# A change to a kernel

A Trainium2 kernel in raw Bass. Each change is traced through the code before it is run; then its result is given, and at the end why.

## The inputs

From the reference program:

~~~python
D_MODEL = 1024
BATCH = 1
SEQ = 512
DEPTH = 2
GRID_W = 64
CTX_LEN = 256
EPS = 1e-6
RET_HEADS = 8
RET_DV = D_MODEL // RET_HEADS
RET_DK = RET_DV // 2
RET_CHUNK = 128
ROPE_BASE = 10000.0
CONF_WIDTH = D_MODEL // 2
CONF_TAPS = 31
HY_WIDTH = D_MODEL // 2
HY_ORDER = 2
HY_SHORT_TAPS = 3
HY_BANDS = 16
HY_EMB = 2 * HY_BANDS + 1
HY_HIDDEN = 64
HY_DECAY_SHORT_PCT = 0.3
HY_DECAY_LONG_PCT = 1.5
HY_DECAY_TARGET = 1e-2
PEER_HEADS = 8
PEER_NKEYS = 128
PEER_EXPERTS = PEER_NKEYS * PEER_NKEYS
PEER_DKEY = D_MODEL // PEER_HEADS
PEER_TOPK = 16
PEER_TOKEN_BLOCK = 128
N_BRANCH = 3
OFF_Q = 0
OFF_K = OFF_Q + RET_HEADS * RET_DK
OFF_V = OFF_K + RET_HEADS * RET_DK
OFF_G = OFF_V + RET_HEADS * RET_DV
OFF_CONF = OFF_G + RET_HEADS * RET_DV
OFF_HY = OFF_CONF + 2 * CONF_WIDTH
OFF_GATE = OFF_HY + (HY_ORDER + 1) * HY_WIDTH
IN_COLS = OFF_GATE + N_BRANCH * D_MODEL
kernel_name = "hybrid_retention_conformer_hyena_peer_dit"
~~~

The reference program's inputs, by name, type and shape:

~~~text
x: float32 [1, 512, 1024]
c: float32 [1, 1024]
ctx: float32 [1, 256, 1024]
c_ctx: float32 [1024]
ada_w: float32 [2, 1024, 6144]
ada_b: float32 [2, 6144]
norm1_g: float32 [2, 1024]
norm2_g: float32 [2, 1024]
w_in: float32 [2, 1024, 8704]
ret_decay_logit: float32 [2, 2, 8]
ret_gn_g: float32 [2, 1024]
w_br_ret: float32 [2, 1024, 1024]
conf_dw_w: float32 [2, 31, 512]
conf_dw_b: float32 [2, 512]
conf_ln_g: float32 [2, 512]
conf_ln_b: float32 [2, 512]
w_br_conf: float32 [2, 512, 1024]
hy_short_w: float32 [2, 3, 1536]
hy_short_b: float32 [2, 1536]
hy_w1: float32 [2, 33, 64]
hy_b1: float32 [2, 64]
hy_freq: float32 [2, 64]
hy_w2: float32 [2, 64, 64]
hy_b2: float32 [2, 64]
hy_w3: float32 [2, 64, 2048]
hy_b3: float32 [2, 2048]
hy_bias: float32 [2, 2, 512]
w_br_hy: float32 [2, 512, 1024]
w_out: float32 [2, 1024, 1024]
peer_wq: float32 [2, 1024, 1024]
peer_keys: float32 [2, 8, 2, 128, 64]
peer_u: float32 [2, 16384, 1024]
peer_v: float32 [2, 16384, 1024]
final_g: float32 [1024]
~~~

## The kernel

This version passes the check below. Parts that the changes do not touch are left out, as marked.

~~~python
import math
from contextlib import ExitStack
import numpy as np
import concourse.bass as bass
from concourse import mybir
F32 = mybir.dt.float32
U32 = mybir.dt.uint32
F32R = mybir.dt.float32r
BF16 = mybir.dt.bfloat16
ALU = mybir.AluOpType
ACT = mybir.ActivationFunctionType
AX = mybir.AxisListType
ds = bass.ds
P = 128
D = 1024
KC = D // P
SEQ, CTX = 512, 256
DEPTH = 2
EPS = 1e-6
GRID_W = 64
HEADS, DK, DV = 8, 64, 128
# ... lines 22 to 25 left out
NK = 128
TOPK = 16
NMIX, NQ = 92, 8
LOW = -3.0e38
# ... lines 30 to 38 left out
        self.sem = stack.enter_context(nc.semaphore(name))
        self.base = 0
    def at(self, n):
        return n + self.base
    def add(self, n):
        self.base += n
def build(nc, xT, cT, ctxT, final_g, ada, mix, peer_u, peer_uv, peer_rows, peer_v, par, hw1, hw2, hw3, keys, k_mats, k_rope,
          k_dec, k_decc, k_feat_x, k_feat_c, k_win_x, k_win_c, k_dft_x, k_dft_c, out):
    stack = ExitStack()
    with stack:
        M0 = -(-(14208 + NPAR + 267) // 8) * 8
# ... lines 50 to 52 left out
        ps = stack.enter_context(nc.psum_tensor("psum", [P, 8, 512], F32))
        spec_d = nc.dram_tensor("spec_scratch", (2, 2, P, 4 * 2 * 512), F32, kind="Internal").ap()
# ... lines 55 to 60 stand in the diff
        loaded = [new(f"weights_loaded_{k}") for k in range(4)]
        blocks_done = new("blocks_done")
        bank_free = new("bank_free")
# ... lines 64 to 66 left out
        pe_a, pe_b = new("pe_first"), new("pe_second")
# ... lines 68 to 81 left out
        rows_out, columns_done = new("ada_rows_out"), new("ada_columns_done")
        root_ready = new("root_ready")
        gates_in = [new("gates_loaded_0"), new("gates_loaded_1")]
        rows_in = [new(f"expert_rows_loaded_{k}") for k in range(6)]
        gate_stored = [new("gate_half_stored_0"), new("gate_half_stored_1")]
# ... lines 87 to 94 stand in the diff
        ctx_rows_in = [new(f"ctx_rows_loaded_{k}") for k in range(6)]
        short_begun = new("short_filter_begun")
# ... lines 97 to 100 left out
        keys_in = new("keys_loaded")
# ... lines 102 to 106 left out
        def area(at, *shape):
            n = int(np.prod(shape))
            v = flat(at, n)
            if len(shape) == 2:
                v = v.rearrange("p (a b) -> p a b", b=shape[1])
            if len(shape) == 3:
                v = v.rearrange("p (a b c) -> p a b c", b=shape[1], c=shape[2])
            return v
        T_OF = {"X": SEQ, "C": CTX}
# ... lines 116 to 119 left out
        ring = area(9216, 4, 1024)
# ... lines 121 to 133 left out
        SEG = {"X": 0, "C": 1}
        def par_of(name):
            a, n = PCOL[name]
            return pars[:, a:a + n]
        runs = []
# ... lines 139 to 150 stand in the diff
        place = [0]
        def v_block(l, i):
            return peer_uv[l * NK * P + i * P:l * NK * P + (i + 1) * P, D:2 * D]
        def block_of(entry):
            kind, l, n = entry
            if kind == "peer":
                return peer_u[l, n % 2] if n < 2 else v_block(l, n % 2)
            return tables[kind][l, n]
        def load_ahead(eng, n):
            at, j = place[0] + 4, 0
            ahead = order[at:at + n]
            while j < len(ahead):
# ... lines 163 to 166 left out
                if kind != "peer" and whole > 4:
                    with eng.Fori(0, whole // 4) as i:
                        for k in range(4):
                            eng.wait_ge(blocks_done.sem, blocks_done.at(4 * i + (j + k + 1)))
                            eng.dma_start(ring[:, k, :], tables[kind][l, ds(4 * i + (first + k), 1)].rearrange("o p n -> p (o n)"))\
                               .then_inc(loaded[k].sem, 16)
                else:
                    for k in range(whole):
                        eng.wait_ge(blocks_done.sem, blocks_done.at(j + k + 1))
                        eng.dma_start(ring[:, k, :], block_of(ahead[j + k])).then_inc(loaded[k].sem, 16)
# ... lines 177 to 192 left out
        def split_tensor(name, at, *shape):
# ... lines 194 to 210 left out
        def act_round_block(act, hi2, j, n, k):
            act.wait_ge(loaded[k % 4].sem, loaded[k % 4].at(4 * j + (16 * (k // 4) + 16)))
            act.wait_ge(blocks_done.sem, blocks_done.at(j + (k - 1)))
            act.activation(hi2[:, k % 2, :], ring[:, k % 4, :], ACT.Copy).then_inc(block_hi.sem, 1)
# ... lines 215 to 230 left out
        def skewed_after_norm(n, prepare, finish):
            for j in range(n):
                if 2 < j + 1 < n:
                    prepare(4 * ((j + 1) // 4), (j + 1) % 4)
                finish(j // 4, j % 4)
        def pe_split_block(pe, hi2, first, n0, j, k, x, T):
            pe.wait_ge(block_lo.sem, block_lo.at(j + (n0 + k + 1)))
            pe.wait_ge(bank_free.sem, bank_free.at(j + (first + k + 1)))
            for kc in range(KC):
                c = slice(kc * P, (kc + 1) * P)
                last = pe_products(pe, ps[:, k, 0:T], (hi2[:, k % 2, c], ring_lo[:, k, c]),
                                   (x[0][:, kc, :], x[1][:, kc, :]), kc == 0, kc == KC - 1)
            last.then_inc(blocks_done.sem, 1)
# ... lines 244 to 247 left out
        def pe_linear_after_norm(pe, hi2, n, x, T):
            for j in range(2, n):
                pe_split_block(pe, hi2, 0, 0, 4 * (j // 4), j % 4, x, T)
# ... lines 251 to 276 left out
        def gather_ctx(pool, kind, first, end):
            late = P - LATE_ROWS[kind]
            table = peer_v if kind == "adds" else peer_rows
            for q in range(first, end):
                to, landed, _ = ctx_place(kind, q)
# ... lines 282 to 321 left out
        def load_filter_features(dma, s):
            T = T_OF[s]
            k_feat = k_feat_x if s == "X" else k_feat_c
            dma.dma_start(area(M0 + 36096 + (512 if s == "C" else 0), T)[0:EMB, :], k_feat).then_inc(filter_in[0].sem, 16)
# ... lines 326 to 328 left out
        DFT_AT = {"X": M0 + 16512, "C": M0 + 20608}
        def load_filter_tables(dma, s):
            nt = T_OF[s] // P
            k_win, k_dft = (k_win_x, k_dft_x) if s == "X" else (k_win_c, k_dft_c)
            dma.dma_start(area(WIN_AT[s], nt * 1024), k_win).then_inc(filter_in[1].sem, 16)
# ... lines 334 to 339 stand in the diff
        def pe_ada_half(pe, h):
            pair = 2 * (h % 2)
            for k in (pair, pair + 1):
                pe.wait_ge(loaded[k].sem, loaded[k].at(16 * (h // 2) + 16))
            if h >= 2:
                pe.wait_ge(rows_out.sem, rows_out.at(h - 1))
            for kc in range(KC):
                q = kc % 4
# ... lines 348 to 372 stand in the diff
            ada_begun.add(1)
            streamed(48, 0)
# ... lines 375 to 424 left out
                sp.dma_start(res_flat["C"], ctxT).then_inc(consts_in.sem, 16)
                sp.dma_start(res_flat["X"], xT).then_inc(consts_in.sem, 16)
                sp.dma_start(fin_g, final_g).then_inc(consts_in.sem, 16)
            @block.vector
            def _(dve):
                dve.memset(eps, EPS)
                dve.memset(lt[:, 0, :], 0.0).then_inc(bank_free.sem, 4)
        def stage_filters(l, seqs):
            with_ada = l == 0
# ... lines 434 to 465 left out
                def _(sp):
                    if with_ada:
                        load_ahead(sp, 48)
                        sp.wait_ge(consts_in.sem, consts_in.at(48))
                    else:
                        sp.dma_start(ctx_id, ctx_ids_d[1]).then_inc(ctx_in.sem, 16)
                        sp.dma_start(ctx_gate, ctx_gates_d[1]).then_inc(ctx_in.sem, 16)
                @block.gpsimd
                def _(pool):
                    for s in seqs:
                        pool.wait_ge(table_kept.sem, table_kept.at(turn_of[s] + 2 * nt[s]))
                        for o in range(2):
                            pool.dma_start(spec_d[SEG[s], o, :, 0:nt[s] * 1024], flat(a + 3072 + nt[s] * 1024 * o, nt[s] * 1024))\
                                .then_inc(spec_stored.sem, 16)
# ... lines 480 to 741 left out
        def stage_norm(s, norm, dst, rs):
            T = T_OF[s]
            with nc.Block() as block:
                @block.scalar
                def _(act):
                    for kc in range(KC):
                        act.activation(dst[:, kc, :], res[s][:, kc, :], ACT.Square).then_inc(act_a.sem, 1)
                    act.wait_ge(pe_a.sem, pe_a.at(1))
                    act.activation(rs, ps[:, 7, 0:T], ACT.Sqrt, bias=eps).then_inc(root_ready.sem, 1)
                    for kc in range(KC):
                        act.wait_ge(dve_a.sem, dve_a.at(kc + 1))
                        if norm < 2:
                            act.activation(dst[:, kc, :], dst[:, kc, :], ACT.Identity,
                                           scale=amp[:, 2 * norm + SEG[s], kc:kc + 1],
                                           bias=mod[:, 24 * norm + kc, SEG[s]:SEG[s] + 1])
                        else:
                            act.activation(dst[:, kc, :], dst[:, kc, :], ACT.Copy, scale=fin_g[:, kc:kc + 1])
                @block.tensor
                def _(pe):
                    for kc in range(KC):
                        pe.wait_ge(act_a.sem, act_a.at(kc + 1))
                        last = pe.matmul(ps[:, 7, 0:T], mean_d, dst[:, kc, :], start=kc == 0, stop=kc == KC - 1)
                    last.then_inc(pe_a.sem, 1)
                @block.vector
                def _(dve):
                    dve.wait_ge(root_ready.sem, root_ready.at(1))
                    dve.reciprocal(rs, rs)
                    dve.drain()
                    for kc in range(KC):
                        dve.tensor_tensor(dst[:, kc, :], res[s][:, kc, :], rs, ALU.mult).then_inc(dve_a.sem, 1)
            act_a.add(KC)
# ... lines 773 to 782 stand in the diff
                        for t in range(2):
                            sp.dma_start(ctx_ids_d[t], ctx_ids[t]).then_inc(store_done.sem, 16)
                            sp.dma_start(ctx_gates_d[t], ctx_gates[t]).then_inc(store_done.sem, 16)
                        sp.wait_ge(store_done.sem, store_done.at(64))
                if beside:
                    @block.gpsimd
                    def _(pool):
                        gather_ctx(pool, beside, 0, FIRST_ROWS + 3)
                        if after_filters:
                            pool.wait_ge(spec_stored.sem, spec_stored.at(0))
                        gather_ctx(pool, beside, FIRST_ROWS + 3, FIRST_ROWS + 6)
                @block.scalar
                def _(act):
                    for kc in range(KC):
                        act.activation(dst[:, kc, :], res[s][:, kc, :], ACT.Square).then_inc(chunk_summed.sem, 1)
                    for k in range(2):
                        act_round_block(act, hi2, 0, 0, k)
                    act.wait_ge(pe_a.sem, pe_a.at(1))
                    act.activation(rs, ps[:, 7, 0:T], ACT.Sqrt, bias=eps).then_inc(root_ready.sem, 1)
# ... lines 802 to 902 left out
        def stage_project(s, m, full, beside=None):
            T, nt = m["T"], m["nt"]
            n_qk = 8 if full else 4
            total = 44 if full else 12
# ... lines 907 to 917 left out
                def _(sp):
                    if beside == "dots":
                        sp.dma_start(ctx_rows_d[0], ctx_turned).then_inc(store_done.sem, 16)
                    load_ahead(sp, total)
# ... lines 922 to 924 left out
                    def _(pool):
                        late = P - LATE_ROWS[beside]
                        gather_ctx(pool, beside, FIRST_ROWS + 6, late)
                        pool.wait_ge(bank_free.sem, bank_free.at(32 + 4))
                        gather_ctx(pool, beside, late, P)
# ... lines 930 to 1067 left out
        def stage_retention(s, m):
# ... lines 1069 to 1082 left out
            rs = area(a + 640, T)
# ... lines 1084 to 1103 left out
            with nc.Block() as block:
                @block.sync
                def _(sp):
                    sp.dma_start(lag, k_dec).then_inc(lag_in.sem, 16)
                    if s == "X":
                        sp.dma_start(cos, k_rope[0]).then_inc(rope_in.sem, 16)
                        sp.dma_start(sin, k_rope[1]).then_inc(rope_in.sem, 16)
                    sp.dma_start(decc.rearrange("p a b -> p (a b)"), k_decc).then_inc(consts_in.sem, 16)
# ... lines 1112 to 1165 left out
                def _(pe):
                    def score(i):
# ... lines 1168 to 1173 left out
                        for h in range(2):
                            rows = slice(DK * h, DK * h + DK)
# ... lines 1176 to 1347 left out
        def stage_conformer(s, m):
# ... lines 1349 to 1351 left out
            tmp, sq, rs = area(a + 6144, 4, T), area(a + 8192, 4, T), area(a + 10240, T)
# ... lines 1353 to 1363 left out
                def _(sp):
                    sp.dma_start(m["fwd"].rearrange("p a b c -> p (a b c)"), m["k_dft"][0]).then_inc(consts_in.sem, 16)
                    load_ahead(sp, 16)
# ... lines 1367 to 1464 left out
        def stage_hyena(s, m):
# ... lines 1466 to 1480 left out
            def half(u):
# ... lines 1482 to 1506 left out
                def _(sp):
                    sp.dma_start(m["hp_flat"][:, 0:nt * 1024], spec_d[SEG[s], 0, :, 0:nt * 1024]).then_inc(gates_in[0].sem, 16)
                    sp.dma_start(inv.rearrange("p a b c -> p (a b c)"), k_dft[1]).then_inc(consts_in.sem, 16)
                    sp.dma_start(spec[1][0], spec_d[SEG[s], 1, :, 0:2048]).then_inc(gates_in[1].sem, 16)
                    if ne > 1:
                        sp.wait_ge(spectrum_read.sem, spectrum_read.at(1))
                        sp.dma_start(spec[1][1], spec_d[SEG[s], 1, :, 2048:4096]).then_inc(gates_in[0].sem, 16)
# ... lines 1514 to 1630 left out
        def stage_merge_out(s, m):
# ... lines 1632 to 1640 left out
            with nc.Block() as block:
                @block.sync
                def _(sp):
                    load_ahead(sp, OUT + 8)
# ... lines 1645 to 1716 left out
                def _(dve):
# ... lines 1718 to 1732 left out
                    def add_out(k):
                        dve.wait_ge(blocks_done.sem, blocks_done.at(OUT + k + 1))
                        x = res_flat[s][:, T * k:T * k + T]
                        dve.scalar_tensor_tensor(x, ps[:, k % 4, 0:T], mod[:, 16 + k, SEG[s]:SEG[s] + 1], x, ALU.mult, ALU.add)\
                           .then_inc(bank_free.sem, 1)
# ... lines 1738 to 1764 left out
            block_lo.add(OUT + 8)
            streamed(OUT + 8, OUT + 8)
# ... lines 1767 to 1789 stand in the diff
            streamed(8, 8)
        def mixer(l, s):
            m = both[s]
            beside = None if s == "C" else "dots" if l < DEPTH - 1 else "adds"
# ... lines 1794 to 1806 left out
        ht = {"X": area(M0, KC, SEQ), "C": area(M0 + 4096, KC, CTX)}
        gate_half = [area(M0 + 12288 + 8192 * h, NK, 64) for h in range(2)]
# ... lines 1809 to 1814 stand in the diff
        TD_OF = [TD if l != HALVED else TD - P // 2 for l in range(DEPTH)]
        row_id = [area(7808 + 128 * g, P).bitcast(U32) for g in range(2)]
        gate_in = area(7552, P)
        ctx_ids = [area(M0 + 19576, P).bitcast(U32), ctx_id]
# ... lines 1819 to 1821 left out
        half_ids, half_gates = area(M0 + 38160, P).bitcast(U32), area(M0 + 38312, P)
        half_ids_in, half_gates_in = area(8000, P // 2).bitcast(U32), area(8064, P // 2)
# ... lines 1824 to 1826 left out
        def stage_select(l, s, with_ada):
            T = T_OF[s]
            dense = DENSE if s == "X" else 0
# ... lines 1830 to 1838 stand in the diff
            half_f = area(small + 2304, 2, 8, TOPK)
            picked = area(small + 2560, 3, 128)
            row_f = area(small + 2944, 128)
            total = area(small + 3328, 8)
# ... lines 1843 to 1859 left out
            halved = s == "X" and l == HALVED
            two = s == "X" and l != HALVED
            TE = TD_OF[l]
            twice = area(M0 + 4096, KC, 2, P // 2)
            def chunks_of(t):
                return CHUNKS // 2 if halved and t == dense - 1 else CHUNKS
            def last_exponent(n):
                return 27 if n < dense else chunks_of(n - 1) - 1
# ... lines 1868 to 1898 stand in the diff
                        last.then_inc(pe_a.sem, 1)
                    def turn(t):
# ... lines 1901 to 1904 left out
                    def gates(t, n):
# ... lines 1906 to 1909 left out
                        for q in range(4):
                            last = pe.matmul(ps[:, n % 2, q * P:(q + 1) * P], hot_j[n % 3][:, q, :], hot_i[n % 3][:, q, :],
# ... lines 1912 to 1924 stand in the diff
                            turn(n - 1)
                        if n + 1 < nt:
                            scores(n + 1, 0)
                        if n > dense and n + 1 < nt:
                            scores(n + 1, 1)
                        if n <= dense:
                            for k in range(chunks_of(n - 1)):
# ... lines 1932 to 1941 stand in the diff
                    if halved:
                        pe.wait_ge(twice_ready.sem, twice_ready.at(1))
                        for kc in range(KC):
                            pe.transpose(ps[:, 4 + kc // 4, (kc % 4) * P:(kc % 4 + 1) * P],
                                         twice[:, kc].rearrange("p a b -> p (a b)"), ident)
                @block.scalar
# ... lines 1948 to 1954 stand in the diff
                        act.wait_ge(dve_c.sem, dve_c.at(n + 1))
                        act.activation(best, best, ACT.Exp).then_inc(act_a.sem, 1)
# ... lines 1957 to 1964 left out
                    def store(t, half):
                        act.wait_ge(act_b.sem, act_b.at(CHUNKS * t + 16 * half + 16))
# ... lines 1967 to 1969 left out
                        act.dma_start(gate_d[:, :, at:at + 64].rearrange("i p t -> p i t"), gate_half[half]).then_inc(gate_stored[half].sem, 16)
                    def keep(t, n):
                        half, at = n // 16, 4 * (n % 16)
                        if at == 0:
                            act.wait_ge(gate_stored[half].sem, gate_stored[half].at(16 * t))
# ... lines 1975 to 1988 stand in the diff
                            continue
                        act.wait_ge(turned.sem, turned.at(n))
                        for k in range(chunks_of(n - 1)):
                            weigh(n - 1, k)
                            if k > 0:
# ... lines 1994 to 2001 stand in the diff
                                act.activation(h_hi[:, :, 0:TE % P], ht["X"][:, :, TE - TE % P:TE], ACT.Copy).then_inc(tokens_rounded.sem, 1)
                            if k == last_exponent(n):
                                exponentials(n)
                                if n + 1 < nt:
# ... lines 2006 to 2011 stand in the diff
                        if t < 0 or t >= dense:
                            return
                        if t == dense - 1:
                            first, end = (min(chunks_of(t), -(-3 * n * chunks_of(t) // (2 * CHUNKS))) for n in (first, end))
                        for n in range(first, end):
# ... lines 2017 to 2026 left out
                            if not both_16(n):
# ... lines 2028 to 2041 stand in the diff
                                hots(o, 1, 2)
# ... lines 2043 to 2049 left out
                        for h in range(8):
                            for r in range(2):
                                dve.max(top[:, h, r, 8:16], sc2[:, h, r, :])
                            if h % 4 == 3:
                                hots(o, 10 + h // 4, 11 + h // 4)
                        dve.drain()
                        for h in range(8):
                            for r in range(2):
# ... lines 2058 to 2063 stand in the diff
                                          top[:, :, 1, 0:3].unsqueeze(3).broadcast_to([P, 8, 3, TOPK - 4]), ALU.add)
                        dve.drain()
                        hots(o, 15, 16)
                        dve.tensor_copy(top_halves, top_u.rearrange("p h r a -> p r h a"))
# ... lines 2068 to 2085 left out
                                dve.tensor_tensor(h_lo[:, kc, TE % P:TE], ht["X"][:, kc, 0:TE - TE % P],
                                                  h_hi[:, kc, TE % P:TE].bitcast(F32), ALU.subtract)
                            if halved:
                                dve.wait_ge(tokens_rounded.sem, tokens_rounded.at(KC + 1))
                                dve.tensor_tensor(h_lo[:, :, 0:TE % P], ht["X"][:, :, TE - TE % P:TE], h_hi[:, :, 0:TE % P].bitcast(F32),
                                                  ALU.subtract)
# ... lines 2092 to 2119 left out
                        listed = top_halves.rearrange("p r h a -> p (r h) a").unsqueeze(2).broadcast_to([P, 16, TOPK, TOPK])
# ... lines 2121 to 2145 left out
                    for n in range(dense):
                        pick(n)
                        weights(picked[:, 2, :].rearrange("p (h k) -> p h k", k=TOPK)).then_inc(dve_a.sem, 1)
                        if halved and n == dense - 1:
# ... lines 2150 to 2152 left out
                            dve.tensor_scalar(half_ids, row_f, float(l * NK * P), None, ALU.add).then_inc(half_picked.sem, 1)
# ... lines 2154 to 2169 left out
                    if halved:
                        dve.wait_ge(pe_b.sem, pe_b.at(sum(chunks_of(t) for t in range(dense))))
                        for r in range(2):
                            last = dve.tensor_copy(twice[:, :, r, :], ht["X"][:, :, TE:TD])
                        last.then_inc(twice_ready.sem, 1)
                        dve.tensor_tensor(fold, ident[:, 0:P // 2], ident[:, P // 2:P], ALU.add)
                        dve.wait_ge(half_in.sem, half_in.at(64))
                        dve.tensor_copy(row_ids[:, :, 2], half_ids_in)
                        dve.tensor_copy(slot_gate(l)[:, :, 2], half_gates_in)
                    if two:
# ... lines 2180 to 2186 stand in the diff
                tokens_rounded.add(KC + 1 if halved else KC)
            if halved:
                twice_ready.add(1)
            chunks = sum(chunks_of(t) for t in range(dense))
            for half, c in enumerate(gate_stored):
                c.add(16 * (dense - (1 if halved and half else 0)))
# ... lines 2193 to 2203 stand in the diff
            turned.add(dense)
            dve_a.add(dense)
            dve_c.add(nt)
            if with_ada:
# ... lines 2208 to 2221 left out
        rows = [area(M0 + 2048 * q, 2 * D) for q in range(6)]
# ... lines 2223 to 2229 left out
        query_split = {s: (split_tensor("q_hi" + s, M0 + 6144, KC, T_OF[s]), split_tensor("q_lo" + s, at, KC, T_OF[s]),
                           split_tensor("q_ring_hi" + s, M0 + 10240, 2, 1024)) for s, at in (("X", M0 + 12288), ("C", M0 + 8192))}
        def stage_experts(l):
            halved = l == HALVED
# ... lines 2234 to 2255 left out
            with nc.Block() as block:
# ... lines 2257 to 2290 left out
                def _(pool):
                    for q in range(NK * 3 // 2 if halved else NK * 2):
                        if q >= NBUF:
                            pool.wait_ge(rows_free.sem, rows_free.at(q - NBUF + 1))
                        at = ids[:, q:q + 1] if halved else row_id[q % 2][:, q // 2:q // 2 + 1]
                        pool.indirect_dma_start(rows[q % NBUF], None, peer_uv, bass.IndirectOffsetOnAxis(ap=at, axis=0))\
                            .then_inc(rows_in[q % NBUF].sem, 16)
# ... lines 2298 to 2387 left out
                def _(dve):
# ... lines 2389 to 2396 left out
                    def weigh(b, k):
                        if k % 2 == 0:
                            half = (k // 2) % 2
# ... lines 2400 to 2464 left out
        def stage_merge_experts(l):
# ... lines 2466 to 2468 left out
            with nc.Block() as block:
                if l < DEPTH - 1:
                    @block.sync
                    def _(sp):
                        load_filter_weights(sp, l + 1)
                        load_filter_features(sp, "X")
                        load_filter_heads(sp, l + 1)
                        load_filter_tables(sp, "X")
                @block.scalar
                def _(act):
                    for q in range(DENSE):
                        act.activation(dense_rows[q], ps[:, 2 * q:2 * q + 2, :].rearrange("p a b -> p (a b)"), ACT.Copy)\
                           .then_inc(act_a.sem, 1)
                @block.tensor
                def _(pe):
                    pe.wait_ge(act_a.sem, act_a.at(DENSE))
                    for n, (s, tiles) in enumerate(parts):
                        for kc in range(KC):
# ... lines 2487 to 2496 left out
                            last.then_inc(pe_a.sem, 1)
                @block.vector
                def _(dve):
                    for n, (s, tiles) in enumerate(parts):
                        for kc in range(KC):
                            dve.wait_ge(pe_a.sem, pe_a.at(KC * n + kc + 1))
                            x = res[s][:, kc, 0:P * len(tiles)]
                            dve.scalar_tensor_tensor(x, ps[:, kc, 0:P * len(tiles)], mod[:, 40 + kc, SEG[s]:SEG[s] + 1], x,
                                                     ALU.mult, ALU.add).then_inc(dve_a.sem, 1)
                    if l < DEPTH - 1:
                        dve.tensor_copy(late_gate, mod[:, 40:48, SEG["C"]])
# ... lines 2508 to 2510 left out
        def stage_merge_ctx():
            with nc.Block() as block:
                @block.tensor
                def _(pe):
                    for kc in range(KC):
                        pe.transpose(ps[:, kc, 0:P], ctx_out[:, kc * P:(kc + 1) * P], ident).then_inc(pe_a.sem, 1)
                @block.vector
                def _(dve):
                    for kc in range(KC):
                        dve.wait_ge(pe_a.sem, pe_a.at(kc + 1))
                        x = res["C"][:, kc, P:CTX]
# ... lines 2522 to 2533 stand in the diff
        for l in range(DEPTH):
            last = l == DEPTH - 1
            stage_filters(l, ["X"] if last else ["C", "X"])
# ... lines 2537 to 2546 left out
            def _(sp):
                sp.dma_start(out, m["u"].rearrange("p a b -> p (a b)")).then_inc(store_done.sem, 16)
                sp.wait_ge(store_done.sem, store_done.at(16))
# ... lines 2550 to 2596 left out
def kernel(x, c, ctx, c_ctx, ada_w, ada_b, norm1_g, norm2_g, w_in, ret_decay_logit, ret_gn_g, w_br_ret, conf_dw_w,
# ... lines 2598 to 2603 left out
    mix, par, keys = [], [], []
    for l in range(DEPTH):
# ... lines 2606 to 2608 left out
        order = list(wb[0:24])
# ... lines 2610 to 2627 left out
        par.append(np.concatenate([parts[n] for n in _cols], 1))
# ... lines 2629 to 2655 left out
~~~

## The check

Each version is built for the chip and then run in the instruction-level simulator with its race detector on. The run must end, and the outputs must be finite and agree with the reference within bounds. A version can fail by a data race, a semaphore race, a deadlock, NaN or inf, wrong values, a read of memory that it has not written, or a refusal by the build. The simulator fills memory that was never written with NaN and refuses most reads of bytes that still belong to an earlier tile.

## Change 1, to the kernel above

~~~diff
--- before.py
+++ after.py
@@ -55,6 +55,7 @@
         gate_d = nc.dram_tensor("gate_scratch", (NK, P, SEQ), F32, kind="Internal").ap()
         ctx_rows_d = nc.dram_tensor("ctx_rows_scratch", (2, P, D), F32, kind="Internal").ap()
         ctx_ids_d = nc.dram_tensor("ctx_ids_scratch", (2, P, P), U32, kind="Internal").ap()
+        ada_d = nc.dram_tensor("ada_scratch", (P, 96), F32, kind="Internal").ap()
         ctx_gates_d = nc.dram_tensor("ctx_gates_scratch", (2, P, P), F32, kind="Internal").ap()
         def new(name):
             return Count(nc, stack, name)
@@ -87,8 +88,10 @@
         weighted, equal_ready = new("weighted_hots_ready"), new("equal_hots_ready")
         pe_c, turned = new("pe_third"), new("picks_turned")
         scores_kept = new("score_halves_kept")
+        ada_kept, ada_moved = new("ada_columns_kept"), new("ada_columns_moved")
         tokens_rounded, twice_ready = new("dense_tokens_rounded"), new("half_tile_doubled")
         zeros_ready, own_rows_kept = new("zeros_ready"), new("gathered_tile_rows_kept")
+        first_scored, first_kept = new("first_tile_scored"), new("first_tile_scores_kept")
         half_picked, half_in = new("half_tile_picked"), new("half_tile_slots_loaded")
         rows_free, dots_ready, gelu_ready = new("expert_rows_free"), new("dots_ready"), new("small_gelu_ready")
         ctx_in, ctx_free, ctx_gelu = new("ctx_slots_loaded"), new("ctx_rows_free"), new("ctx_gelu_ready")
@@ -139,12 +142,10 @@
         runs.append(("ada", 0, 0, 48))
         for l in range(DEPTH):
             if l == 0:
-                runs += [("mix", l, 0, NMIX), ("mix", l, NMIX, NQ), ("mix", l, 0, NMIX)]
+                runs += [("mix", l, 0, NMIX), ("mix", l, NMIX, NQ), ("ada", l + 1, 0, 48), ("mix", l, 0, NMIX)]
             else:
                 runs += [("mix", l, 0, 44), ("mix", l, 4, 12), ("mix", l, 44, NMIX - 44)]
             runs.append(("mix", l, NMIX, NQ))
-            if l < DEPTH - 1:
-                runs.append(("ada", l + 1, 0, 48))
             runs.append(("peer", l, 0, 4))
         tables = {"ada": ada, "mix": mix}
         order = [(r, l, n + k) for r, l, n, m in runs for k in range(m)]
@@ -334,6 +335,7 @@
             dma.dma_start(area(DFT_AT[s], nt * T_OF[s]), k_dft[0]).then_inc(filter_in[2].sem, 16)
         ADA_ROW, ADA_COL = 6, 7
         ada_rows = area(6144, 2, 256)
+        ada_rows_late, ada_raw_late = area(M0 + 24576, 2, 256), area(M0 + 25088, 96)
         ada_raw = area(7680, 96)
         ada_columns = ps[:, ADA_COL, 0:96]
         cs_fold = area(o + 265, 2)
@@ -348,25 +350,25 @@
                 last = pe.matmul(ps[32 * q:32 * q + 2, ADA_ROW, 256 * (h % 2):256 * (h % 2) + 256], cs[:, kc, :],
                                  ring[:, pair:pair + 2, kc * P:(kc + 1) * P], start=kc < 4, stop=kc >= 4)
             last.then_inc(blocks_done.sem, 2)
-        def pe_ada_columns(pe, h):
+        def pe_ada_columns(pe, h, rows=ada_rows):
             pe.wait_ge(rows_out.sem, rows_out.at(h + 1))
             for k in range(2):
                 at = 4 * h + 2 * k
-                last = pe.matmul(ada_columns[:, at:at + 2], ada_rows[:, h % 2, k * P:(k + 1) * P], cs_fold, start=True, stop=True)
+                last = pe.matmul(ada_columns[:, at:at + 2], rows[:, h % 2, k * P:(k + 1) * P], cs_fold, start=True, stop=True)
             last.then_inc(columns_done.sem, 1)
-        def pe_ada(pe, h):
+        def pe_ada(pe, h, rows=ada_rows):
             if h > 0:
-                pe_ada_columns(pe, h - 1)
+                pe_ada_columns(pe, h - 1, rows)
             if h < 24:
                 pe_ada_half(pe, h)
-        def act_ada(act, h):
+        def act_ada(act, h, rows=ada_rows):
             act.wait_ge(blocks_done.sem, blocks_done.at(2 * h + 2))
-            act.activation(ada_rows[:, h % 2, :], ps[:, ADA_ROW, 256 * (h % 2):256 * (h % 2) + 256], ACT.Copy).then_inc(rows_out.sem, 1)
+            act.activation(rows[:, h % 2, :], ps[:, ADA_ROW, 256 * (h % 2):256 * (h % 2) + 256], ACT.Copy).then_inc(rows_out.sem, 1)
         def dve_ada_begin(dve):
             dve.memset(ps[:, ADA_ROW, :], 0.0).then_inc(ada_begun.sem, 1)
-        def dve_ada(dve):
+        def dve_ada(dve, to=ada_raw):
             dve.wait_ge(columns_done.sem, columns_done.at(24))
-            dve.tensor_copy(ada_raw, ada_columns)
+            return dve.tensor_copy(to, ada_columns)
         def counted_ada():
             rows_out.add(24)
             columns_done.add(24)
@@ -773,10 +775,14 @@
             root_ready.add(1)
             pe_a.add(1)
             dve_a.add(KC)
-        def stage_norm_split(s, norm, dst, rs, x, split, after_filters=False, beside=None):
+        def stage_norm_split(s, norm, dst, rs, x, split, after_filters=False, beside=None, keys_of=None):
             T = T_OF[s]
             hi, lo, hi2 = split
             with nc.Block() as block:
+                if keys_of is not None:
+                    @block.sync
+                    def _(sp):
+                        sp.dma_start(keys_sb.rearrange("p a b -> p (a b)"), keys[keys_of]).then_inc(keys_in.sem, 16)
                 if beside == "dots":
                     @block.sync
                     def _(sp):
@@ -1767,23 +1773,73 @@
         def stage_query(s, split, evacuate, l):
             T = T_OF[s]
             x_hi, x_lo, hi2 = split
+            queries = qp[:, 0:8 * T].rearrange("p (h t) -> p h t", t=T)
             with nc.Block() as block:
                 @block.sync
                 def _(sp):
-                    sp.dma_start(keys_sb.rearrange("p a b -> p (a b)"), keys[l]).then_inc(keys_in.sem, 16)
                     load_ahead(sp, 8)
                 @block.tensor
                 def _(pe):
-                    pe_linear_after_norm(pe, hi2, 8, (x_hi, x_lo), T)
+                    def first_scores(h):
+                        pe.wait_ge(bank_free.sem, bank_free.at(4 + h + 1))
+                        if h >= 4:
+                            pe.wait_ge(first_kept.sem, first_kept.at(h - 3))
+                        pe.matmul(ps[:, 4 + h % 4, 0:256], queries[:, h, 0:P], keys_sb[:, h, :],
+                                  start=True, stop=True).then_inc(first_scored.sem, 1)
+                    pe.wait_ge(keys_in.sem, keys_in.at(16))
+                    first_scores(0)
+                    first_scores(1)
+                    for j in range(2, 8):
+                        pe_split_block(pe, hi2, 0, 0, 4 * (j // 4), j % 4, (x_hi, x_lo), T)
+                        if j > 2:
+                            first_scores(j - 1)
+                    first_scores(7)
                 @block.scalar
                 def _(act):
-                    skewed_after_norm(8, lambda j, k: act_round_block(act, hi2, j, 0, k), lambda i, k: None)
+                    def copy_first(h):
+                        act.wait_ge(first_scored.sem, first_scored.at(h + 1))
+                        act.activation(first_sc[:, h].rearrange("p a b -> p (a b)"), ps[:, 4 + h % 4, 0:256],
+                                       ACT.Copy).then_inc(first_kept.sem, 1)
+                    def copies(i, k):
+                        j = 4 * i + k
+                        if j < 2:
+                            copy_first(j)
+                        if j > 2:
+                            copy_first(j - 1)
+                    skewed_after_norm(8, lambda j, k: act_round_block(act, hi2, j, 0, k), copies)
+                    copy_first(7)
                 @block.vector
                 def _(dve):
                     def keep(i, k):
                         dve.wait_ge(blocks_done.sem, blocks_done.at(4 * i + (k + 1)))
                         evacuate(dve, i, k).then_inc(bank_free.sem, 1)
+                        if 4 * i + k == 1:
+                            listed(0)
+                            listed(1)
+                        if 4 * i + k > 2:
+                            listed(4 * i + k - 1)
+                    def listed(n):
+                        if n < 8:
+                            dve.wait_ge(first_kept.sem, first_kept.at(n + 1))
+                        dve.drain()
+                        for r in range(2):
+                            if n < 8:
+                                dve.max(top[:, n, r, 0:8], first_sc[:, n, r, :])
+                            if 0 <= n - 1 < 8:
+                                h = n - 1
+                                dve.match_replace(first_sc2[:, h, r, :], top[:, h, r, 0:8], first_sc[:, h, r, :], LOW)
+                                dve.max_index(top_u[:, h, r, 0:8], top[:, h, r, 0:8], first_sc[:, h, r, :])
+                            if 0 <= n - 2 < 8:
+                                h = n - 2
+                                dve.max(top[:, h, r, 8:16], first_sc2[:, h, r, :])
+                            if 0 <= n - 3 < 8:
+                                h = n - 3
+                                dve.max_index(top_u[:, h, r, 8:16], top[:, h, r, 8:16], first_sc2[:, h, r, :])
                     skewed_after_norm(8, lambda j, k: dve_rest_block(dve, hi2, j, k), keep)
+                    for n in range(7, 11):
+                        listed(n)
+            first_scored.add(8)
+            first_kept.add(8)
             block_hi.add(8)
             block_lo.add(8)
             keys_in.add(16)
@@ -1809,6 +1865,10 @@
         qp = area(M0 + 28672, 8 * SEQ)
         keys_sb = area(M0 + 32768, 8, 256)
         small = M0 + 34816
+        first_sc, first_sc2 = area(M0 + 20480, 8, 2 * NK), area(M0 + 22528, 8, 2 * NK)
+        first_sc, first_sc2 = (x.rearrange("p h (r k) -> p h r k", k=NK) for x in (first_sc, first_sc2))
+        top = area(small + 1024, 8, 2, TOPK)
+        top_u = area(small + 1280, 8, 2, TOPK).bitcast(U32)
         DENSE = 3
         TD = DENSE * P
         HALVED = 1
@@ -1830,9 +1890,6 @@
             gathered = [3] if s == "X" else [0, 1]
             nt = dense + len(gathered)
             CHUNKS = 32
-            top = area(small + 1024, 8, 2, TOPK)
-            top_i = area(small + 1280, 8, 2, TOPK)
-            top_u = top_i.bitcast(U32)
             best = area(small + 1792, 8, TOPK)
             best_u = area(small + 1920, 8, TOPK).bitcast(U32)
             half_u = area(small + 2048, 2, 128).bitcast(U32)
@@ -1868,31 +1925,30 @@
             with nc.Block() as block:
                 @block.sync
                 def _(sp):
-                    def load(n, first, end):
-                        for k in range(first, end):
-                            j = 12 * n + k
-                            source = block_of(order[place[0] + 4 + j]) if n == nt - 1 else ada[l + 1, j + 4]
-                            sp.wait_ge(blocks_done.sem, blocks_done.at(j + 1))
-                            sp.dma_start(ring[:, k % 4, :], source).then_inc(loaded[k % 4].sem, 16)
                     if two:
                         sp.dma_start(row_id[1], ctx_ids_d[0]).then_inc(ctx_in.sem, 16)
                         sp.dma_start(gate_in, ctx_gates_d[0]).then_inc(ctx_in.sem, 16)
-                    for n in range(nt):
-                        if with_ada:
-                            load(n, 0, 7)
-                        if halved and n == dense:
-                            sp.wait_ge(half_picked.sem, half_picked.at(1))
-                            for to, x in ((half_ids_in, half_ids), (half_gates_in, half_gates)):
-                                for r in range(2):
-                                    sp.dma_start(to[64 * r:64 * r + 64, :], x[64:P, 64 * r:64 * r + 64]).then_inc(half_in.sem, 16)
-                        if with_ada:
-                            load(n, 7, 12)
+                    if s == "X" and l < DEPTH - 1:
+                        sp.dma_start(ada_raw, ada_d).then_inc(ada_moved.sem, 16)
+                    if with_ada:
+                        for j in range(48):
+                            sp.wait_ge(blocks_done.sem, blocks_done.at(j + 1))
+                            sp.dma_start(ring[:, j % 4, :], block_of(order[place[0] + 4 + j])).then_inc(loaded[j % 4].sem, 16)
+                        sp.wait_ge(ada_kept.sem, ada_kept.at(1))
+                        sp.dma_start(ada_d, ada_raw_late).then_inc(ada_moved.sem, 16)
+                    if halved:
+                        sp.wait_ge(half_picked.sem, half_picked.at(1))
+                        for to, x in ((half_ids_in, half_ids), (half_gates_in, half_gates)):
+                            for r in range(2):
+                                sp.dma_start(to[64 * r:64 * r + 64, :], x[64:P, 64 * r:64 * r + 64]).then_inc(half_in.sem, 16)
+                    if with_ada or s == "X" and l < DEPTH - 1:
+                        sp.wait_ge(ada_moved.sem, ada_moved.at(16))
                 @block.tensor
                 def _(pe):
                     def scores(n, half):
                         t = tile_of(n)
-                        if 2 * n + half > 0:
-                            pe.wait_ge(scores_kept.sem, scores_kept.at(2 * n + half))
+                        if 2 * (n - 1) + half > 0:
+                            pe.wait_ge(scores_kept.sem, scores_kept.at(2 * (n - 1) + half))
                         for h in range(4 * half, 4 * half + 4):
                             last = pe.matmul(ps[:, 2 + (h % 4) // 2, (h % 2) * 256:(h % 2) * 256 + 256], q3[:, h, P * t:P * t + P],
                                              keys_sb[:, h, :], start=True, stop=True)
@@ -1912,13 +1968,11 @@
                                              start=True, stop=True)
                         last.then_inc(pe_b.sem, 1)
                     pe.wait_ge(keys_in.sem, keys_in.at(0))
-                    scores(0, 0)
-                    scores(0, 1)
                     scores(1, 0)
                     if with_ada:
                         pe.wait_ge(ada_begun.sem, ada_begun.at(1))
-                        for h in range(6):
-                            pe_ada(pe, h)
+                        for h in range(10):
+                            pe_ada(pe, h, ada_rows_late)
                     scores(1, 1)
                     for n in range(1, nt):
                         if n <= dense:
@@ -1932,10 +1986,9 @@
                                 gates(n - 1, k)
                                 if k == last_exponent(n) and n + 1 < nt:
                                     scores(n + 1, 1)
-                                if with_ada and 5 <= k < 29 and k % 4 == 1:
-                                    pe_ada(pe, 6 * n + k // 4 - 1)
                     if with_ada:
-                        pe_ada(pe, 24)
+                        for h in range(10, 25):
+                            pe_ada(pe, h, ada_rows_late)
                     if s == "X":
                         for kc in range(KC):
                             pe.transpose(ps[:, 2 + kc // 4, (kc % 4) * P:(kc % 4 + 1) * P], ht["X"][:, kc, TD:SEQ], ident)
@@ -1948,7 +2001,7 @@
                 def _(act):
                     def copy_scores(n):
                         for half in range(2):
-                            act.wait_ge(pe_a.sem, pe_a.at(2 * n + half + 1))
+                            act.wait_ge(pe_a.sem, pe_a.at(2 * (n - 1) + half + 1))
                             act.activation(sc[:, 4 * half:4 * half + 4].rearrange("p a b c -> p (a b c)"),
                                            ps[:, 2:4, :].rearrange("p a b -> p (a b)"), ACT.Copy).then_inc(scores_kept.sem, 1)
                     def exponentials(n):
@@ -1975,14 +2028,16 @@
                         act.wait_ge(pe_b.sem, pe_b.at(CHUNKS * t + n + 1))
                         act.activation(gate_half[half][:, :, at:at + 4], ps[:, n % 2, :].rearrange("p (t i) -> p i t", t=4), ACT.Copy)\
                            .then_inc(act_b.sem, 1)
-                    copy_scores(0)
                     if with_ada:
-                        for h in range(6):
-                            act_ada(act, h)
+                        for h in range(10):
+                            act_ada(act, h, ada_rows_late)
                     exponentials(0)
                     copy_scores(1)
                     for n in range(1, nt):
                         if n > dense:
+                            if with_ada:
+                                for h in range(10, 20):
+                                    act_ada(act, h, ada_rows_late)
                             exponentials(n)
                             if n + 1 < nt:
                                 copy_scores(n + 1)
@@ -1994,8 +2049,6 @@
                                 keep(n - 1, k - 1)
                             if k == 17:
                                 store(n - 1, 0)
-                            if with_ada and 7 <= k < 31 and k % 4 == 3:
-                                act_ada(act, 6 * n + k // 4 - 1)
                             if n == dense and k < KC:
                                 act.activation(h_hi[:, k, TE % P:TE], ht["X"][:, k, 0:TE - TE % P], ACT.Copy).then_inc(tokens_rounded.sem, 1)
                             if n == dense and halved and k == KC:
@@ -2006,6 +2059,9 @@
                                     copy_scores(n + 1)
                         keep(n - 1, chunks_of(n - 1) - 1)
                         store(n - 1, chunks_of(n - 1) // 16 - 1)
+                    if with_ada:
+                        for h in range(20, 24):
+                            act_ada(act, h, ada_rows_late)
                 @block.vector
                 def _(dve):
                     def hots(t, first, end):
@@ -2028,14 +2084,12 @@
                                 last = dve.tensor_tensor(hot_j[n % 3], iota4, picked_t[:, 1, at].unsqueeze(2).broadcast_to([P, 4, NK]),
                                                          ALU.is_equal)
                             last.then_inc(equal_ready.sem, 1)
-                    def pick(n):
+                    def list_keys(n):
                         o = n - 1
-                        hots(o, 0, 1)
-                        dve.wait_ge(scores_kept.sem, scores_kept.at(2 * n + 1))
-                        dve.memset(total, 0.0)
+                        dve.wait_ge(scores_kept.sem, scores_kept.at(2 * (n - 1) + 1))
                         for h in range(8):
                             if h == 4:
-                                dve.wait_ge(scores_kept.sem, scores_kept.at(2 * n + 2))
+                                dve.wait_ge(scores_kept.sem, scores_kept.at(2 * (n - 1) + 2))
                             for r in range(2):
                                 dve.max(top[:, h, r, 0:8], sc[:, h, r, :])
                             if h == 4:
@@ -2058,6 +2112,12 @@
                                 dve.max_index(top_u[:, h, r, 8:16], top[:, h, r, 8:16], sc2[:, h, r, :])
                             if h % 2 == 1 and h > 1:
                                 hots(o, 11 + h // 2, 12 + h // 2)
+                    def pick(n):
+                        o = n - 1
+                        hots(o, 0, 1)
+                        dve.memset(total, 0.0)
+                        if n > 0:
+                            list_keys(n)
                         dve.tensor_tensor(by_row[:, :, 0:4, :], top[:, :, 0, 0:4].unsqueeze(3).broadcast_to([P, 8, 4, TOPK]),
                                           top[:, :, 1, :].unsqueeze(2).broadcast_to([P, 8, 4, TOPK]), ALU.add)
                         dve.tensor_tensor(by_row[:, :, 4:7, 4:], top[:, :, 0, 4:].unsqueeze(2).broadcast_to([P, 8, 3, TOPK - 4]),
@@ -2180,7 +2240,11 @@
                         dve.wait_ge(ctx_in.sem, ctx_in.at(32))
                         dve.tensor_copy(slot_gate(l)[:, :, 1], gate_in)
                     if with_ada:
-                        dve_ada(dve)
+                        dve_ada(dve, ada_raw_late).then_inc(ada_kept.sem, 1)
+            if with_ada:
+                ada_kept.add(1)
+            if with_ada or s == "X" and l < DEPTH - 1:
+                ada_moved.add(16)
             if two:
                 ctx_in.add(32)
             if s == "X":
@@ -2193,11 +2257,11 @@
             if halved:
                 half_picked.add(1)
                 half_in.add(64)
-            pe_a.add(2 * nt)
+            pe_a.add(2 * (nt - 1))
             pe_b.add(chunks)
             pe_c.add(dense)
             act_a.add(nt)
-            scores_kept.add(2 * nt)
+            scores_kept.add(2 * (nt - 1))
             act_b.add(chunks)
             weighted.add(chunks)
             equal_ready.add(chunks)
@@ -2522,12 +2586,12 @@
                         dve.scalar_tensor_tensor(x, ps[:, kc, 0:P], late_gate[:, kc:kc + 1], x, ALU.mult, ALU.add)
             pe_a.add(KC)
         def choose(l, s):
-            stage_norm_split(s, 1, ht[s], area(small, T_OF[s]), area(M0 + 16384, KC, T_OF[s]), query_split[s])
+            stage_norm_split(s, 1, ht[s], area(small, T_OF[s]), area(M0 + 16384, KC, T_OF[s]), query_split[s], keys_of=l)
             def keep(dve, i, k):
                 T = T_OF[s]
                 return dve.tensor_copy(qp[:, ds(4 * T * i + k * T, T)], ps[:, k, 0:T])
             stage_query(s, query_split[s], keep, l)
-            stage_select(l, s, l < DEPTH - 1 and s == "X")
+            stage_select(l, s, l < DEPTH - 1 and s == "C")
         def experts(l):
             stage_experts(l)
             stage_merge_experts(l)
~~~

### Trace

1. Hunks in order.
 - New DRAM scratch `ada_d` (P, 96). New semaphores `ada_kept`, `ada_moved`, `first_scored`, `first_kept`.
 - `runs`: layer 1's 48 ada blocks move to directly after the first query run.
 - New `ada_rows_late` (M0+24576, 512 floats) and `ada_raw_late` (M0+25088, 96). The ada helpers take a `rows` or `to` argument.
 - `stage_norm_split` takes `keys_of` and loads `keys_sb`.
 - `stage_query` scores tile 0 into banks 4–7, copies to `first_sc` and lists the top 16 into `top`/`top_u`.
 - `first_sc` (M0+20480) and `first_sc2` (M0+22528), 2048 floats each; `top`, `top_u` move outward.
 - `stage_select`: tile 0's scores go, counts fall by 2, ada moves to the C stage, and its result travels through `ada_d`. `memset(total)` moves up and `list_keys` is split out.
 - `choose`: `keys_of=l`, `with_ada` for C.

2. Space. For X, `query_split` covers M0+6144..16384 (hi 6144..10240, ring hi 10240..12288, lo 12288..16384), and x covers 16384..20480. `first_sc` is 20480..22528 and `first_sc2` 22528..24576; `qp` starts at 28672, `keys_sb` at 32768, `small` at 34816. `rs` ends at 35328, below `top` at 35840. Does `gate_half[1]` (20480..28672) clash? It is written only in `stage_select`, a later Block, and tile 0's path there uses only `top` and `top_u`. No printed overlap in the query stage.

3. `ada_rows_late` and `ada_raw_late` also lie inside `gate_half[1]`. For C, `dense = 0`, so `keep` and `store` never run there, and X's select comes later. The placement of `sc` and its relatives is in left-out lines; X's live gate halves occupy 12288..28672 with the same names, so nothing printed puts them there.

4. Keys. The load increments `keys_in` by 16 in the norm stage; the base advances only after `stage_query`. There PE waits `keys_in.at(16)` and select waits `at(0)` after the advance, so both thresholds name the same 16. `beside` is None in `choose`, so the two printed `block.sync` bodies never meet.

5. `first_scores(h)` waits `bank_free.at(4 + h + 1)`. The initial credit is 4 (`pe_split_block` for block 4 asks for 5, evacuation of block 0). So h=0 needs 5, evacuation 0; h=7 needs 12, evacuation 7. Each guards exactly the head of `qp` that it reads.

6. Deadlock in the query stage? The skewed loop prepares for j+1 = 3..7.
 - DVE j=0 evacuates block 0; j=1 evacuates block 1, then `listed(0)`, `listed(1)` wait `first_kept` 1 and 2. PE has issued heads 0 and 1 before any split block, and ACT copies 0 and 1 before preparing block 3. Met.
 - Block 3: DVE prepares it, keeps block 2 (done count 3). PE runs split 3, then head 2, which needs evacuation 2, already passed by DVE. DVE then prepares 4, keeps 3, and `listed(2)` waits `first_kept` 3. ACT at j=3 prepares block 4 (needs done count 3), then copies head 2. Met.
 - Middle, j=5: PE split 5 needs DVE's preparation at j=4, which precedes `keep(4)`; head 4 needs evacuation 4 and `first_kept` 1. Met.
 - End: PE split 7, heads 6 and 7; ACT at j=7 copies 6, then 7; DVE keeps 7, then lists 6..10. Met.

7. Banks: split blocks use 0–3, heads use 4–7. Head 4 reuses bank 4 after `first_kept.at(1)`, head 7 bank 7 after 4. The norm's use of bank 7 belongs to an earlier Block. The PSUM page of the Trainium skill has two engines on one bank and quadrant raise an error; here ACT reads one bank after its semaphore while PE writes another.

8. `listed` pipelining: call n takes max of head n, replaces and indexes n-1, second max n-2, second index n-3. Every producer sits in an earlier call and each call begins with `dve.drain()`. That matters, since the Trainium skill's VectorE page says a same-engine read after write is not safe by order alone. Calls are 0,1 (j=1), 2..6 (j=3..7), 7..10: all eight heads, both halves, finish.

9. Select counts. `scores(1,0)` has no wait, `scores(1,1)` waits 1, `scores(2,0)` waits 2. ACT waits `pe_a` 1 and 2 for n=1, DVE waits `scores_kept` 1 and 2. The totals 2*(nt-1) agree. Could `copy_scores(1)` overwrite live data? ACT runs `exponentials(0)` first, which waits `dve_c`. `pick(0)` reads `top` from an earlier Block. The earlier `memset(total)` stays behind the previous tile's reads of `total` by a `dve.drain()` between them. No count disagrees.

10. C with ada, nt=2. PE: scores(1,0), ada halves 0..9, scores(1,1), then 10..24. ACT: rows 0..9, `exponentials(0)`, `copy_scores(1)`, rows 10..19, `exponentials(1)`, rows 20..23. Half 10 first issues columns 9, needing `rows_out` 10, already given. `scores(1,1)` needs the first copy, which follows `exponentials(0)`; DVE's `pick(0)` needs neither `scores(1,1)` nor that copy. Half 24 issues columns 23 only, reaching 24. Bank 6: half h follows columns h-1, which wait for ACT's copy h-1, so PE never writes while ACT reads. The line that calls `dve_ada_begin` in select is left out.

11. Stream order. After C's query, `load_ahead(sp, 8)` brought query 4..7 and ada 0..3; select loads 48 further (ada 4..47, then mix 0..3). Block j waits `blocks_done` j+1; each half gives 2, and `loaded` gets 12 transfers per slot. X's query then preloads the four peer blocks, as layer 1's order already has it.

12. `ada_d`: DVE copies after `columns_done` 24, increments `ada_kept`; sync stores and waits 16. X's select, a later Block, loads into `ada_raw` (7680..7776), beside `gate_in` ending at 7680 and `row_id` at 7808, and waits 16. `ada_moved` adds 16 in both. The DMA page's rule that completion semaphores give order is met. The consumer of `ada_raw` comes afterwards, in unprinted lines.

13. Weighing. No fault followed to its end. The riskiest new access is PE reading `qp` while DVE still fills other heads, closed by `bank_free.at(4 + h + 1)`; next is reuse of the late ada areas, closed by `dense = 0` for C. The residue is hidden placement and the unseen `dve_ada_begin` call. The forecast is a pass.

Verdict before the run: it passes the check (chance of passing: 81 in 100).

### Result

The version passed the check.

## Why change 1 passed

A near version deadlocked:

~~~text
DeadlockException: Deadlock detected!
simulate(): machine quiescent with 6 timeline(s) still parked — deadlock:
  Core 0: PL waits for SP, SP waits for PL.
  The program has branches, so an instruction said to be still to come may never run.
  Core 0: PL is stuck at I-13478 (EventSemaphore): barrier_Pool_Activation_PE_DVE_SP_gather (Sem96) is 3 and must be >= 4. SP I-15715 (Drain, just before kernel.py:320) would add 1, but comes 51 instructions after I-13476, where SP is stuck; 76 more instructions would add to it.
[cut]
~~~

From that version to this one:

~~~diff
--- before.py
+++ after.py
@@ -1926,4 +1926,7 @@
                 @block.sync
                 def _(sp):
+                    if two:
+                        sp.dma_start(row_id[1], ctx_ids_d[0]).then_inc(ctx_in.sem, 16)
+                        sp.dma_start(gate_in, ctx_gates_d[0]).then_inc(ctx_in.sem, 16)
                     if s == "X" and l < DEPTH - 1:
                         sp.dma_start(ada_raw, ada_d).then_inc(ada_moved.sem, 16)
~~~

The change rewrites the sync body of `stage_select`. It could most easily have broken by losing an increment that the `load` helper and loop stood beside. The two DMAs under `if two:` fill `row_id[1]` and `gate_in`, adding 16 + 16 = 32 to `ctx_in`. DVE still has `dve.wait_ge(ctx_in.sem, ctx_in.at(32))` before it copies `gate_in` into `slot_gate(l)`, and `ctx_in.add(32)` follows the Block. `two` is true only for X in layer 0.

The near version differs only by lacking those DMAs. No other line printed in this stage adds to `ctx_in`, so the wait cannot be met. The rule is from the code: a wait needs increments that reach its threshold.

The message shows PL at a gather barrier at 3, needing 4, with SP also parked; DVE's entry is not shown. Likely DVE is parked on `ctx_in` and is the missing arrival, while SP awaits the barrier's release and its named later `Drain` is only a candidate increment.

The other new waits are supplied too. The first-tile pipeline gives eight `first_scored` and eight `first_kept`, `listed` drains before dependent steps, and both `ada_moved` DMAs give the 16 their stages wait for.

On a chip. No chip run of this version is shown, and a pass in the simulator leaves that open.

The trace in hindsight. The forecast was right. Steps 5 to 8 decided most of it: `bank_free` 5 to 12 guards heads 0 to 7, `first_kept` 1 to 4 frees banks 4 to 7, and listing calls 0 to 10 finish. Steps 9 to 12 recount correctly. The trace never tested the `ctx_in` pair that the near version lost; step 12 mentions `gate_in` and `row_id` only as addresses. The pass settles, for the simulator, the doubts on the left-out `sc` placement (step 3), the unseen `dve_ada_begin` call (step 10) and the unprinted consumers of `ada_raw` (step 12).

To carry over. When a queue's body in a Block is rewritten, list each semaphore it raised before and match every surviving wait on the other engines to an increment still issued, including the conditional loads beside the removed loop.
